# A change to a kernel

A Trainium2 kernel in Tile for eight cores. Each change is traced through the code before it is run; then its result is given, and at the end why.

## The inputs

From the reference program:

~~~python
D_MODEL = 1024
BATCH = 1
SEQ = 1024
DEPTH = 1
D_RNN = D_MODEL
RG_HEADS = 4
RG_BLOCK = D_RNN // RG_HEADS
RG_C = 8.0
CONV4_WIDTH = 4
D_CONV = D_MODEL
CONV3_WIDTH = 3
D_FF = ((8 * D_MODEL + 3 * 256 - 1) // (3 * 256)) * 256
PLE_DIM = 256
EPS = 1e-6
IN_SPLITS = (D_RNN, D_RNN, D_CONV, D_CONV, D_CONV, D_MODEL, D_MODEL)
W_IN = sum(IN_SPLITS)
IN_OFFSETS = tuple(int(v) for v in np.cumsum(IN_SPLITS)[:-1])
kernel_name = "hybrid_rglru_shortconv_block"
_drawn_inputs = setup_float32
def setup_float32(seed: int = 0) -> dict:
    key = jax.random.key(0)
    ks = jax.random.split(key, 20)
    def nrm(k, shape, fan_in):
        return jax.random.normal(k, shape, jnp.float32) * (fan_in ** -0.5)
    def gain(k, shape):
        return 1.0 + 0.05 * jax.random.normal(k, shape, jnp.float32)
    def bias(k, shape):
        return 0.02 * jax.random.normal(k, shape, jnp.float32)
    x = jax.random.normal(ks[0], (BATCH, SEQ, D_MODEL), jnp.float32)
    p = jax.random.normal(ks[1], (DEPTH, BATCH, SEQ, PLE_DIM), jnp.float32)
    g_mix = gain(ks[2], (DEPTH, D_MODEL))
    w_in = nrm(ks[3], (DEPTH, D_MODEL, W_IN), D_MODEL)
    conv4_w = nrm(ks[4], (DEPTH, CONV4_WIDTH, D_RNN), CONV4_WIDTH)
    conv4_b = bias(ks[5], (DEPTH, D_RNN))
    w_rg_r = nrm(ks[6], (DEPTH, RG_HEADS, RG_BLOCK, RG_BLOCK), RG_BLOCK)
    b_rg_r = bias(ks[7], (DEPTH, RG_HEADS, RG_BLOCK))
    w_rg_i = nrm(ks[8], (DEPTH, RG_HEADS, RG_BLOCK, RG_BLOCK), RG_BLOCK)
    b_rg_i = bias(ks[9], (DEPTH, RG_HEADS, RG_BLOCK))
    a_c = jax.random.uniform(ks[10], (DEPTH, D_RNN), jnp.float32, minval=0.9, maxval=0.999)
    a0 = a_c ** (1.0 / RG_C)
    lru_lambda = jnp.log(a0) - jnp.log1p(-a0)
    conv3_w = nrm(ks[11], (DEPTH, CONV3_WIDTH, D_CONV), CONV3_WIDTH)
    w_out = nrm(ks[12], (DEPTH, D_MODEL, D_MODEL), D_MODEL)
    g_ffn = gain(ks[13], (DEPTH, D_MODEL))
    w_gate_up = nrm(ks[14], (DEPTH, D_MODEL, 2 * D_FF), D_MODEL)
    w_down = nrm(ks[15], (DEPTH, D_FF, D_MODEL), D_FF)
    g_ple = gain(ks[16], (DEPTH, D_MODEL))
    w_ple_gate = nrm(ks[17], (DEPTH, D_MODEL, D_MODEL), D_MODEL)
    w_ple = nrm(ks[18], (DEPTH, PLE_DIM, D_MODEL), PLE_DIM)
    g_final = gain(ks[19], (D_MODEL,))
    return {"x": x, "p": p, "g_mix": g_mix, "w_in": w_in, "conv4_w": conv4_w,
            "conv4_b": conv4_b, "w_rg_r": w_rg_r, "b_rg_r": b_rg_r, "w_rg_i": w_rg_i,
            "b_rg_i": b_rg_i, "lru_lambda": lru_lambda, "conv3_w": conv3_w, "w_out": w_out,
            "g_ffn": g_ffn, "w_gate_up": w_gate_up, "w_down": w_down, "g_ple": g_ple,
            "w_ple_gate": w_ple_gate, "w_ple": w_ple, "g_final": g_final}
def setup_float32(seed=0):
    import zlib
    import numpy as np
    out = dict(_drawn_inputs(seed))
    spreads = {}
    factors = {'b_rg_r': 62.554, 'b_rg_i': 38.711, 'g_ple': 7.587}
    for name, (base, spread) in spreads.items():
        noise = np.random.default_rng([zlib.crc32(name.encode()), seed]).standard_normal(out[name].shape)
        drawn = base * np.exp(spread * noise) if base else spread * noise
        out[name] = __import__('jax').numpy.asarray(drawn.astype(out[name].dtype))
    for name, factor in factors.items():
        out[name] = (out[name] * factor).astype(out[name].dtype)
    return out
def setup_inputs():
    return {k: jnp.asarray(v).astype(jnp.bfloat16) for k, v in setup_float32(0).items()}
~~~

## The kernel

This version passes the check below.

~~~python
from contextlib import ExitStack
from concourse import mybir, bass
from concourse.masks import make_identity
from concourse.libnrt import PhysicalAddress, get_dma_mask_from_physical, logical_to_physical_core_id
from concourse.replica_groups import get_hbm_peer
BF = mybir.dt.bfloat16
F32 = mybir.dt.float32
ALU = mybir.AluOpType
ACT = mybir.ActivationFunctionType
ET = mybir.EngineType
EPS = 1e-6
GROUPS = [list(range(8))]
HALF = 512
TOK = 64
FFH = 1408
CHUNKS = ((0, 512), (512, 512), (1024, 384))
def input_shard_spec():
    own = ("core_a", "core_b", "hbm")
    return {
        "w_rg_r": (None, None, None, "hbm"),
        "w_rg_i": (None, None, None, "hbm"),
        "b_rg_r": (None, ("core_a", "core_b"), "hbm"),
        "b_rg_i": (None, ("core_a", "core_b"), "hbm"),
        "lru_lambda": (None, own),
        "w_down": (None, "hbm", None),
        "conv3_w": (None, None, own),
        "conv4_w": (None, None, own),
        "conv4_b": (None, own),
    }
def kernel(tc, ins, outs):
    nc = tc.nc
    pe, act, dve, pool, sp = nc.tensor, nc.scalar, nc.vector, nc.gpsimd, nc.sync
    pid = sp.partition_id()
    par = pid % 2
    oth = (pid // 2) * 2 + (pid + 1) % 2
    with ExitStack() as es:
        cpool = es.enter_context(tc.sbuf_pool(name="const", bufs=1))
        wpool = es.enter_context(tc.sbuf_pool(name="wts", bufs=1))
        spool = es.enter_context(tc.sbuf_pool(name="stream", bufs=2))
        psum = es.enter_context(tc.psum_pool(name="psum", bufs=1))
        es.enter_context(tc.manual_schedule(engines={ET.PE, ET.Activation, ET.SP, ET.DVE, ET.Pool}))
        def mm_tile(name):
            return psum.tile([128, 512], F32, name=name, tag="mm", bufs=4)
        def aux_tile(name):
            return psum.tile([128, 512], F32, name=name, tag="aux", bufs=2)
        def tp_f32(name):
            return psum.tile([128, 512], F32, name=name, tag="tp", bufs=2)
        def tp_tile(name, shape):
            return psum.tile(shape, BF, name=name, tag="tp", bufs=2)
        rowsA = cpool.tile([32, 128], BF, name="rowsA")
        dve.memset(rowsA[:], 0.0)
        rowsG = cpool.tile([8, 128], BF, name="rowsG")
        rowsC = cpool.tile([16, 128], BF, name="rowsC")
        dve.memset(rowsC[:], 0.0)
        expo = cpool.tile([128, 2], F32, name="expo")
        dve.memset(expo[:], -0.5)
        mone = cpool.tile([128, 1], F32, name="mone")
        dve.memset(mone[:], -1.0)
        ident = cpool.tile([128, 128], BF, name="ident")
        make_identity(nc, ident[:])
        pairs = {}
        for kf in (1, 4):
            pairs[kf] = cpool.tile([128, 128], F32, name=f"pair{kf}")
            dve.memset(pairs[kf][:], 0.0)
            for a in range(2):
                for b in range(2):
                    dve.tensor_scalar(pairs[kf][a * 64:(a + 1) * 64, b * 64:(b + 1) * 64],
                                      ident[a * 64:(a + 1) * 64, a * 64:(a + 1) * 64], kf / 1024, None, op0=ALU.mult)
        sel = []
        for a in range(2):
            sel.append(cpool.tile([128, 128], F32, name=f"sel{a}"))
            dve.memset(sel[a][:], 0.0)
            dve.tensor_copy(sel[a][:, a * 64:(a + 1) * 64], pairs[1][:, 0:64])
        wout = wpool.tile([128, 8, 1024], BF, name="wout")
        wgu = wpool.tile([128, 8, 2 * FFH], BF, name="wgu")
        wd = wpool.tile([128, 11, 1024], BF, name="wd")
        wpg = wpool.tile([128, 8, 1024], BF, name="wpg")
        wpl = wpool.tile([128, 2, 1024], BF, name="wpl")
        ppool = es.enter_context(ExitStack())
        p1 = ppool.enter_context(tc.sbuf_pool(name="p1", bufs=1))
        queue = []
        def ld(out, in_, limit=896 * 1024, after=None):
            q = sp.dma_start(out=out, in_=in_)
            ahead = 0
            for other, size in reversed(queue):
                if ahead + size > limit:
                    tc.add_manual_dep(
                        q.ins, other.ins.name,
                        mybir.DependencyInfo(mybir.DependencyClass.Sync, mybir.DependencyReason.DATA),
                        reason="bound the loads in flight")
                    break
                ahead += size
            if after is not None:
                tc.add_manual_dep(
                    q.ins, after.ins.name,
                    mybir.DependencyInfo(mybir.DependencyClass.Sync, mybir.DependencyReason.DATA),
                    reason="let a broadcast go first")
            size = 2
            for n in out.shape:
                size *= n
            queue.append((q, size))
        x_ap = ins["x"][0]
        xt = p1.tile([128, 1024], BF, name="xt")
        for s in range(2):
            ld(xt[s * TOK:(s + 1) * TOK, :], x_ap[bass.ds(pid * TOK + s * HALF, TOK), :])
        act.dma_start(out=rowsG[:], in_=ins["g_mix"][0].rearrange("(k p) -> k p", p=128))
        act.dma_start(out=rowsA[8:9, :], in_=ins["lru_lambda"][:, :])
        pool.dma_start(out=rowsA[9:13, :], in_=ins["conv4_w"][0])
        pool.dma_start(out=rowsA[13:14, :], in_=ins["conv4_b"][:, :])
        pool.dma_start(out=rowsA[14:17, :], in_=ins["conv3_w"][0])
        pool.dma_start(out=rowsA[17:18, :], in_=ins["b_rg_r"][0])
        pool.dma_start(out=rowsA[18:19, :], in_=ins["b_rg_i"][0])
        win = {}
        w_in = ins["w_in"][0].rearrange("(k p) c -> p k c", p=128)
        def load_win(name, blk, idx, after=None):
            win[name] = p1.tile([128, 8, 128], BF, name="win_" + name)
            ld(win[name][:], w_in[:, :, bass.ds(idx * 128 + blk * 1024, 128)], after=after)
        xs = []
        def load_xs(s):
            t = cpool.tile([128, 512], BF, name=f"xs{s}")
            for c in range(2):
                ld(t[c * 64:(c + 1) * 64, :],
                   x_ap[bass.ds(pid * TOK + s * HALF, TOK), c * 512:(c + 1) * 512])
            xs.append(t)
        load_win("Xw", 0, pid)
        load_win("C", 3, pid)
        xbuf = p1.tile([128, 3 + 1024], BF, name="xbuf")
        vbuf = p1.tile([128, 2 + 1024], BF, name="vbuf")
        for t, n in ((xbuf, 3), (vbuf, 2)):
            dve.memset(t[:, 0:n], 0.0)
        hzero = cpool.tile([128, 1], F32, name="hzero")
        dve.memset(hzero[:], 0.0)
        hprev = [hzero[:]]
        def ft(name):
            return p1.tile([128, 512], F32, name=name, tag="f", bufs=5)
        def bt(name):
            return p1.tile([128, 512], BF, name=name, tag="b", bufs=7)
        colsA = cpool.tile([128, 32], F32, name="colsA")
        colsC = cpool.tile([128, 16], F32, name="colsC")
        def columns(rows, cols, n):
            t = tp_tile("tpr", [128, n])
            pe.transpose(t[:], rows[:], ident[0:n, 0:n])
            dve.tensor_copy(cols[:], t[:])
        lam = colsA[:, 8:9]
        w4 = [colsA[:, 9 + i:10 + i] for i in range(4)]
        b4 = colsA[:, 13:14]
        w3 = [colsA[:, 14 + i:15 + i] for i in range(3)]
        hb = cpool.tile([128, 2], F32, name="hb")
        gcol = {"g_ffn": colsC[:, 0:8].rearrange("p (c j) -> p j c", c=2),
                "g_ple": colsC[:, 8:16].rearrange("p (c j) -> p j c", c=2)}
        lt = cpool.tile([128, 8], F32, name="lt")
        l2 = cpool.tile([128, 4], F32, name="l2")
        cc = cpool.tile([128, 2], F32, name="cc")
        def decay():
            act.activation(lt[:, 1:2], lam, ACT.Abs)
            act.activation(lt[:, 2:3], lt[:, 1:2], ACT.Exp, scale=-1.0)
            pool.tensor_scalar(lt[:, 3:4], lt[:, 2:3], 1.0, None, op0=ALU.add)
            act.activation(lt[:, 4:5], lt[:, 3:4], ACT.Ln)
            pool.tensor_scalar(lt[:, 5:6], lt[:, 3:4], -1.0, 1e-30, op0=ALU.add, op1=ALU.max)
            pool.tensor_tensor(lt[:, 6:7], lt[:, 5:6], mone[:], op=ALU.pow)
            pool.tensor_tensor(l2[:, 0:1], lt[:, 4:5], lt[:, 6:7], op=ALU.mult)
            pool.tensor_scalar(l2[:, 1:2], lt[:, 3:4], 1.0, None, op0=ALU.is_equal)
            pool.tensor_tensor(l2[:, 0:1], l2[:, 0:1], l2[:, 1:2], op=ALU.add)
            pool.tensor_tensor(l2[:, 2:3], l2[:, 0:1], lt[:, 2:3], op=ALU.mult)
            pool.tensor_scalar(l2[:, 3:4], lam, -1.0, 0.0, op0=ALU.mult, op1=ALU.max)
            pool.tensor_tensor(lt[:, 7:8], l2[:, 2:3], l2[:, 3:4], op=ALU.add)
            pool.tensor_scalar(cc[:, 0:1], lt[:, 7:8], -4.0, None, op0=ALU.mult)
            pool.tensor_scalar(cc[:, 1:2], lt[:, 7:8], 4.0, None, op0=ALU.mult)
        xT = [[p1.tile([128, 8, 4, TOK], BF, name=f"xT{h}{hf}") for hf in range(2)] for h in range(2)]
        xh = [[p1.tile([128, 4, TOK], BF, name=f"xh{h}{hf}") for hf in range(2)] for h in range(2)]
        def block(h, name, hfs=(0, 1), ps=None):
            ps = mm_tile("ps" + name) if ps is None else ps
            for hf in hfs:
                for k in range(4):
                    pe.matmul(ps[:], win[name][:, hf * 4 + k, :], xT[h][hf][:, :, k, :],
                              start=(hf == 0 and k == 0), stop=(hf == 1 and k == 3))
            return ps
        def conv4(h):
            lo = h * 512
            b = xbuf
            a0 = ft("cva")
            dve.tensor_scalar(a0[:], b[:, lo:lo + 512], w4[0], b4, op0=ALU.mult, op1=ALU.add)
            for j in range(1, 4):
                a1 = ft("cvb") if j < 3 else p1.tile([128, 512], BF, name="xc", tag="xc", bufs=2)
                dve.scalar_tensor_tensor(a1[:], b[:, lo + j:lo + j + 512], w4[j], a0[:], op0=ALU.mult, op1=ALU.add)
                a0 = a1
            return a0
        def entered(buffers, stream, sems=1):
            c = tc.collective(replica_groups=GROUPS, shared_outs=buffers, sems=sems, stream=stream)
            co = c.__enter__()
            return c, co, co.sems
        def pair_send(co, sem, *moves):
            for arm in tc.SwitchCoreId([ET.Pool], n=128):
                peer = get_hbm_peer(arm.pa)
                for out, in_ in moves:
                    co.remote_dma(out, in_, remote_sem=sem, pid=peer.peer_pid, routing_id=peer.peer_routing_id,
                                  dma_engine_mask=peer.peer_dma_mask)
            co.wait_inc(sem, 16 * len(moves), acquire=[out for out, _ in moves])
        hx = [cpool.tile([128, 2, 512], BF, name=f"hx{s}") for s in range(2)]
        sx = [cpool.tile([128, 2], F32, name=f"sx{s}") for s in range(2)]
        def hidden_moves(s):
            return [(t[s][:, 1, :] if t is hx else t[s][:, 1:2], t[s][:, 0, :] if t is hx else t[s][:, 0:1])
                    for t in (hx, sx)]
        mTs = {}
        scrap = cpool.tile([128, 1], F32, name="scrap")
        def preload(func):
            act.activation(scrap[:], hzero[:], func)
        def half(h, hook):
            lo = h * 512
            if h == 0:
                cx, co, rem, xco = first
            else:
                xco = p1.tile([128, 512], BF, name="xco", tag="xco", bufs=2)
                cx, co, (rem,) = entered([xco[:]], f"x{h}")
            if h == 0:
                ps, psC = block(h, "Xw", (0,)), block(h, "C", (0,))
                block(h, "Xw", (1,), ps)
            else:
                ps = block(h, "Xw")
            act.copy(xbuf[:, 3 + lo:3 + lo + 512], ps[:])
            xcw = conv4(h)
            hook("Xw0")
            pair_send(co, rem, (xco[:], xcw[:]))
            if h == 0:
                for hf in range(2):
                    co.wait_inc(sems0[3 + hf], share_n[1, hf], acquire=[xT[1][hf][:]])
            cx.__exit__(None, None, None)
            hook("Xw")
            psC = block(h, "C") if h else block(h, "C", (1,), psC)
            cC = bt("cC")
            act.copy(cC[:], psC[:])
            hook("C")
            psX = block(h, "X3")
            dve.tensor_tensor(vbuf[:, 2 + lo:2 + lo + 512], cC[:], psX[:], op=ALU.mult)
            s0 = p1.tile([128, 512], F32, name="s0", tag="s0", bufs=1)
            pool.tensor_scalar(s0[:], vbuf[:, lo:lo + 512], w3[0], None, op0=ALU.mult)
            s1 = p1.tile([128, 512], F32, name="s1", tag="s1", bufs=1)
            pool.tensor_scalar(s1[:], vbuf[:, lo + 1:lo + 513], w3[1], None, op0=ALU.mult)
            s2 = p1.tile([128, 512], F32, name="s2", tag="s2", bufs=1)
            pool.tensor_scalar(s2[:], vbuf[:, lo + 2:lo + 514], w3[2], None, op0=ALU.mult)
            pool.tensor_tensor(s2[:], s2[:], s1[:], op=ALU.add)
            pool.tensor_tensor(s2[:], s2[:], s0[:], op=ALU.add)
            hook("X3")
            mT = spool.tile([128, 8, TOK], BF, name="mT")
            cx, co, sems = entered([mT[:]] + [t for t, _ in hidden_moves(0)] * h, f"a{h}", sems=1 + h)
            rem = sems[0]
            psY = block(h, "Y")
            G = bt("G")
            act.activation(G[:], psY[:], ACT.Gelu_apprx_tanh)
            hook("Y")
            preload(ACT.Exp)
            if h == 0:
                psB = block(h, "B")
            pg = []
            for gi in range(2):
                pr_ = aux_tile("rg")
                pe.matmul(pr_[:], wrg[:, gi, 0, :], xcw[:], start=True, stop=False)
                pg.append(pr_)
            for gi in range(2):
                pe.matmul(pg[gi][:], wrg[:, gi, 1, :], xco[:], start=False, stop=True)
            if h == 1:
                psB = block(h, "B")
            tr = ft("tr")
            act.activation(tr[:], pg[0][:], ACT.Tanh, bias=hb[:, 0:1], scale=0.5)
            a = p1.tile([128, 512], F32, name="a", tag="a", bufs=1)
            act.activation(a[:], tr[:], ACT.Exp, bias=cc[:, 0:1], scale=cc[:, 0:1])
            th = ft("th")
            act.activation(th[:], tr[:], ACT.Tanh, bias=cc[:, 1:2], scale=cc[:, 1:2])
            ti = bt("ti")
            act.activation(ti[:], pg[1][:], ACT.Tanh, bias=hb[:, 1:2], scale=0.5)
            hook("rg", co, sems)
            a2 = ft("a2")
            dve.tensor_tensor(a2[:], a[:], a[:], op=ALU.mult)
            m2 = ft("m2")
            dve.scalar_tensor_tensor(m2[:], a2[:], 1.0, th[:], op0=ALU.add, op1=ALU.mult)
            mu = ft("mu")
            act.activation(mu[:], m2[:], ACT.Sqrt, scale=0.25)
            preload(ACT.Gelu_apprx_tanh)
            wi = ft("wi")
            dve.scalar_tensor_tensor(wi[:], ti[:], 1.0, xcw[:], op0=ALU.add, op1=ALU.mult)
            yc = bt("yc")
            dve.tensor_tensor(yc[:], s2[:], psB[:], op=ALU.mult)
            u = ft("u")
            dve.tensor_tensor(u[:], wi[:], mu[:], op=ALU.mult)
            hs = p1.tile([128, 512], F32, name="hs", tag="hs", bufs=1)
            dve.tensor_tensor_scan(hs[:], a[:], u[:], hprev[0], op0=ALU.mult, op1=ALU.add)
            if h == 0:
                hprev[0] = cpool.tile([128, 1], F32, name="hlast")[:]
                dve.tensor_copy(hprev[0], hs[:, 511:512])
            psR = block(h, "GR")
            tR = bt("tR")
            act.activation(tR[:], psR[:], ACT.Tanh, scale=0.5)
            hook("GR")
            psG = block(h, "GC")
            tG = bt("tG")
            act.activation(tG[:], psG[:], ACT.Tanh, scale=0.5)
            if h == 1:
                preload(ACT.Silu)
            hook("GC")
            gh = bt("gh")
            dve.tensor_tensor(gh[:], G[:], hs[:], op=ALU.mult)
            e1 = bt("e1")
            dve.scalar_tensor_tensor(e1[:], tR[:], 1.0, gh[:], op0=ALU.add, op1=ALU.mult)
            e2 = bt("e2")
            dve.scalar_tensor_tensor(e2[:], tG[:], 1.0, yc[:], op0=ALU.add, op1=ALU.mult)
            m = p1.tile([128, 512], BF, name="m", tag="m", bufs=2)
            dve.tensor_tensor(m[:], e1[:], e2[:], op=ALU.add)
            n = co.remote_dma_broadcast_einops(mT[:], m[:], remote_sem=rem,
                                               rearrange="R p (S t) -> S p R t", sizes=dict(S=8))
            co.wait_inc(rem, n, acquire=[mT[:]])
            cx.__exit__(None, None, None)
            mTs[h] = mT
        x1 = [spool.tile([128, 512], F32, name=f"x1_{s}", bufs=1) for s in range(2)]
        xb = [spool.tile([128, 512], BF, name=f"xb_{s}", bufs=1) for s in range(2)]
        r_ = {}
        hTs, aTs = {}, {}
        def stats_a(src, out):
            sq = spool.tile([128, 512], BF, name="sqs", tag="sqs", bufs=1)
            act.activation(sq[:], src[:], ACT.Square, accum_out=out)
        def stats_b(terms, k, name):
            me = cpool.tile([128, 1], F32, name=name + "m")
            r = cpool.tile([128, 1], F32, name=name)
            pm = tp_f32("pm")
            for j, (mat, t) in enumerate(terms):
                pe.matmul(pm[:, 0:1], mat[:], t, start=(j == 0), stop=(j == len(terms) - 1))
            dve.tensor_scalar(me[:], pm[:, 0:1], k * EPS, None, op0=ALU.add)
            pool.tensor_tensor(r[:], me[:], expo[:, 0:1], op=ALU.pow)
            return r[:]
        def rstd(terms, k, name):
            return stats_b([(pairs[k], t) for t in terms], k, name)
        def rstd_pair(s):
            return stats_b([(sel[a], sx[s][:, a:a + 1]) for a in range(2)], 1, f"rx{s}")
        def transposed(out, src, gains, js):
            n = len(js)
            tp = tp_tile("tph", [128, n, 2, TOK])
            for i, j in enumerate(js):
                pe.transpose(tp[:, i, :, :], src[:, j * 128:(j + 1) * 128], ident[:])
            sl = slice(js[0], js[0] + n)
            dve.tensor_tensor(out[:, sl, :, :], tp[:],
                              gains[:, sl, :].unsqueeze(3).to_broadcast([128, n, 2, TOK]), op=ALU.mult)
        def hidden_T(s):
            transposed(hx[s][:, 0, :].rearrange("p (j c t) -> p j c t", j=4, c=2), xb[s], gcol["g_ffn"],
                       (0, 1, 2, 3))
        def hidden_T2(s):
            hTs[s] = spool.tile([128, 4, 2, TOK], BF, name="hT", tag="hT", bufs=2)
            transposed(hTs[s][:], xb[s], gcol["g_ple"], (0, 1, 2, 3))
        def colmm(ps, k_pairs, ln=512):
            n = len(k_pairs)
            for i, (lhsT, ra, rb) in enumerate(k_pairs):
                pe.matmul(ps[0:64, :ln], lhsT, ra, start=(i == 0), stop=(i == n - 1))
                pe.matmul(ps[64:128, :ln], lhsT, rb, start=(i == 0), stop=(i == n - 1))
        sums = {}
        def w_out_stage(s):
            ps = mm_tile("pso")
            colmm(ps, [(mTs[s][:, k, :], wout[:, k, 0:512], wout[:, k, 512:1024]) for k in range(8)])
            dve.scalar_tensor_tensor(xb[s][:], ps[:], 0.5, xs[s][:], op0=ALU.mult, op1=ALU.add)
            dve.scalar_tensor_tensor(x1[s][:], ps[:], 0.5, xs[s][:], op0=ALU.mult, op1=ALU.add)
            stats_a(x1[s], sx[s][:, 0:1])
        pss = {}
        def gu_mm(s, ci, up, lo=0, hi=8):
            off, ln = CHUNKS[ci]
            base = FFH * up + off
            if lo == 0:
                pss[s, ci, up] = mm_tile("gu")
            for k in range(lo, hi):
                o = (k % 4 * 2 + k // 4) * TOK
                for a in range(2):
                    pe.matmul(pss[s, ci, up][a * 64:(a + 1) * 64, :ln], hx[s][:, a, o:o + TOK],
                              wgu[:, k, base:base + ln], start=(k == 0), stop=(k == 7))
        def gu_act(s, ci):
            ln = CHUNKS[ci][1]
            sl = late.tile([128, 512], BF, name="sl", tag="sl", bufs=2)
            act.activation(sl[:, :ln], pss[s, ci, 0][:, :ln], ACT.Silu, scale=r_[s])
            avs[s, ci] = late.tile([128, 512], BF, name="av", tag="av", bufs=3)
            dve.scalar_tensor_tensor(avs[s, ci][:, :ln], pss[s, ci, 1][:, :ln], r_[s], sl[:, :ln],
                                     op0=ALU.mult, op1=ALU.mult)
        def gu_chunk(s, ci):
            gu_mm(s, ci, 0)
            gu_mm(s, ci, 1)
            gu_act(s, ci)
        def act_T(s, ci):
            off, ln = CHUNKS[ci]
            nb = ln // 128
            tp = tp_tile("tpa", [128, 4, 128])
            for j in range(nb):
                pe.transpose(tp[:, j, :], avs[s, ci][:, j * 128:(j + 1) * 128], ident[:])
            j0 = off // 128
            dve.tensor_copy(aTs[s][:, j0:j0 + nb, :], tp[:, 0:nb, :])
        psd = {}
        def down(s, slot, lo=0, hi=11):
            if lo == 0:
                psd[s, slot] = aux_tile("psd")
            ps = psd[s, slot]
            for j in range(lo, hi):
                for c in range(2):
                    pe.matmul(ps[c * 64:(c + 1) * 64, :], aTs[s][:, j, slot * TOK:(slot + 1) * TOK],
                              wd[:, j, c * 512:(c + 1) * 512], start=(j == 0), stop=(j == 10 and slot == 1))
        def down_send(s):
            act.copy(ys[s][:], psd[s, 1][:])
            pair_send(co, sems[5 + s], (yr[s][:], ys[s][:]))
        def down_add(s):
            for c in range(2):
                pe.matmul(psd[s, 0][c * 64:(c + 1) * 64, :], ident[:, c * 64:(c + 1) * 64], yr[s][:],
                          start=False, stop=True)
            dve.tensor_tensor(xb[s][:], psd[s, 0][:], x1[s][:], op=ALU.add)
            dve.tensor_tensor(x1[s][:], psd[s, 0][:], x1[s][:], op=ALU.add)
            sums[s] = late.tile([128, 1], F32, name=f"sd{s}")
            stats_a(x1[s], sums[s][:])
        def ple_p(s):
            ps = mm_tile("psp")
            colmm(ps, [(pT[:, k, s, :], wpl[:, k, 0:512], wpl[:, k, 512:1024]) for k in range(2)])
            act.activation(pps[s][:], ps[:], ACT.Copy, scale=0.5)
        def ple_q(s, sl):
            pool.tensor_tensor(x1[s][:, sl], x1[s][:, sl], pps[s][:, sl], op=ALU.add)
        psz = {}
        PIECES = (slice(0, 320), slice(320, 512))
        def ple_mm(s, f):
            psz[s, f] = mm_tile("psz")
            sl = PIECES[f]
            for k in range(8):
                for c in range(2):
                    pe.matmul(psz[s, f][c * 64:(c + 1) * 64, 0:sl.stop - sl.start], hTs[s][:, k % 4, k // 4, :],
                              wpg[:, k, c * 512 + sl.start:c * 512 + sl.stop], start=(k == 0), stop=(k == 7))
        fin = {0: [], 1: []}
        def ple_act(s, f):
            sl = PIECES[f]
            act.activation(tgs[s][:, sl], psz[s, f][:, 0:sl.stop - sl.start], ACT.Tanh, scale=r_[s])
        def ple_dve(s, f):
            sl = PIECES[f]
            tg = tgs[s][:, sl]
            dve.tensor_tensor(tg, tg, pps[s][:, sl], op=ALU.mult)
            dve.tensor_tensor(x1[s][:, sl], tg, x1[s][:, sl], op=ALU.add)
            sq = spool.tile([128, 512], BF, name="sqs", tag="sqs", bufs=1)
            st = late.tile([128, 1], F32, name=f"st{s}{f}")
            act.activation(sq[:, sl], x1[s][:, sl], ACT.Square, accum_out=st[:])
            fin[s].append(st[:])
        def out_send(s, co, sems):
            ev = every[:, :, s * 512:(s + 1) * 512]
            for arm in tc.SwitchCoreId([ET.Pool], n=512):
                node, rank = arm.node_id_4, arm.logical % 8
                root = PhysicalAddress.from_phys(
                    logical_to_physical_core_id(arm.logical - rank, node), node_id=node)
                co.remote_dma(ev[:, rank, :], obs[s][:], remote_sem=sems[rank // 4], pid=root.pnc,
                              routing_id=root.rid,
                              dma_engine_mask=get_dma_mask_from_physical(arm.pa.phys, root.phys))
                if rank:
                    for sem, n in ((sems[0], 4), (sems[1], 2)):
                        for i in range(n):
                            co.remote_sem_update(sem, pid=arm.pa.pnc, routing_id=arm.pa.rid, dma_engine_mask=0xFFFF)
            for g, n in ((0, 64), (1, 32)):
                co.wait_inc(sems[g], n, acquire=[ev[:, g * 4:(g + 1) * 4, :]])
        def out_store(s):
            ev = every[:, :, s * 512:(s + 1) * 512]
            o_v = outs[0][0].rearrange("(s r t) (c f) -> s c t r f", s=2, r=8, c=2)
            for arm in tc.SwitchCoreId([ET.SP], n=512):
                if arm.logical % 8 == 0:
                    for g in range(2):
                        for c in range(2):
                            sp.dma_start(out=o_v[s, c][:, g * 4:(g + 1) * 4, :],
                                         in_=ev[c * 64:(c + 1) * 64, g * 4:(g + 1) * 4, :])
        warm = tp_tile("warm", [128, 128])
        preload(ACT.Exp)
        for i in range(52):
            pe.transpose(warm[:], ident[:], ident[:])
        xco0 = p1.tile([128, 512], BF, name="xco", tag="xco", bufs=2)
        cx0, co0, sems0 = entered([xco0[:]] + [xT[h][hf][:] for h in range(2) for hf in range(2)], "x0", sems=5)
        ms = p1.tile([128, 2], F32, name="ms")
        me = p1.tile([128, 1], F32, name="me0")
        rs = p1.tile([128, 1], F32, name="rs0")
        xn = p1.tile([128, 1024], BF, name="xn")
        act.activation(xn[:, 0:512], xt[:, 0:512], ACT.Square, scale=1.0 / 32, accum_out=ms[:, 0:1])
        dve.scalar_tensor_tensor(xn[:, 512:1024], xt[:, 512:1024], 1.0 / 1024, xt[:, 512:1024],
                                 op0=ALU.mult, op1=ALU.mult, accum_out=ms[:, 1:2])
        dve.scalar_tensor_tensor(me[:], ms[:, 0:1], EPS, ms[:, 1:2], op0=ALU.add, op1=ALU.add)
        pool.tensor_tensor(rs[:], me[:], expo[:, 0:1], op=ALU.pow)
        colsG = cpool.tile([128, 8], F32, name="colsG")
        colt = aux_tile("colt")[:].bitcast(BF)[:, 0:8]
        pe.transpose(colt, rowsG[:], ident[0:8, 0:8])
        dve.tensor_copy(colsG[:], colt)
        for i in range(6):
            pe.transpose(warm[:], ident[:], ident[:])
        tps = []
        for hf in range(2):
            cs = slice(hf * 512, (hf + 1) * 512)
            dve.tensor_scalar(xn[:, cs], xt[:, cs], rs[:], None, op0=ALU.mult)
            tps.append(psum.tile([128, 4, 2, TOK], BF, name="tpx", tag="mm", bufs=4))
            for kk in range(4):
                pe.transpose(tps[hf][:, kk, :, :], xn[:, cs.start + kk * 128:cs.start + (kk + 1) * 128], ident[:])
        share_n = {}
        def share_ev(h, hf):
            return dve.tensor_tensor(xh[h][hf][:], tps[hf][:, :, h, :],
                                     colsG[:, hf * 4:hf * 4 + 4].unsqueeze(2).to_broadcast([128, 4, TOK]), op=ALU.mult)
        def share_send(h, hf):
            share_n[h, hf] = co0.remote_dma_broadcast_einops(
                xT[h][hf][:].rearrange("p r k t -> p r (k t)"), xh[h][hf][:].rearrange("p k t -> p (k t)"),
                remote_sem=sems0[1 + h * 2 + hf], repeat="R p f -> S p R f")
        gate = share_ev(0, 0)
        share_send(0, 0)
        share_ev(0, 1)
        share_send(0, 1)
        columns(rowsA, colsA, 32)
        dve.tensor_scalar(hb[:], colsA[:, 17:19], 0.5, None, op0=ALU.mult)
        for i in range(48):
            pe.transpose(warm[:], ident[:], ident[:])
        load_win("X3", 4, pid, after=gate)
        load_win("Y", 1, pid)
        load_win("B", 2, pid)
        wrg = p1.tile([128, 2, 2, 128], BF, name="wrg")
        for gi, nm in enumerate(("w_rg_r", "w_rg_i")):
            flat = ins[nm][0].rearrange("h i j -> (h i) j")
            ld(wrg[:, gi, 0, :], flat[bass.ds(pid * 128, 128), :])
            ld(wrg[:, gi, 1, :], flat[bass.ds(oth * 128, 128), :])
        load_win("GR", 5, pid)
        load_win("GC", 6, pid)
        load_xs(0)
        load_xs(1)
        w_out_v = ins["w_out"][0].rearrange("(k p) c -> p k c", p=128)
        for q in range(8):
            ld(wout[:, q, :], w_out_v[:, q, :])
        pr = cpool.tile([128, 256], BF, name="pr")
        for s in range(2):
            ld(pr[s * 64:(s + 1) * 64, :], ins["p"][0, 0][bass.ds(pid * TOK + s * HALF, TOK), :])
        wgu_v = ins["w_gate_up"][0].rearrange("(k p) c -> p k c", p=128)
        for off, ln in CHUNKS:
            for up in range(2):
                for kh in range(4):
                    sl = slice(kh * 2, kh * 2 + 2)
                    ld(wgu[:, sl, up * FFH + off:up * FFH + off + ln],
                       wgu_v[:, sl, bass.ds(par * FFH + (up * 2 * FFH + off), ln)])
        wd_v = ins["w_down"][0].rearrange("(k p) c -> p k c", p=128)
        for q in range(11):
            ld(wd[:, q, :], wd_v[:, q, :])
        ld(wpl[:], ins["w_ple"][0].rearrange("(k p) c -> p k c", p=128))
        wpg_v = ins["w_ple_gate"][0].rearrange("(k p) c -> p k c", p=128)
        for q in range(8):
            ld(wpg[:, q, :], wpg_v[:, q, :])
        gfin = cpool.tile([128, 512], BF, name="gfin")
        for c in range(2):
            ld(gfin[c * 64:(c + 1) * 64, :], ins["g_final"][c * 512:(c + 1) * 512].partition_broadcast(64))
        for hf in range(2):
            share_ev(1, hf)
            co0.wait_inc(sems0[1 + hf], share_n[0, hf], acquire=[xT[0][hf][:]])
        for hf in range(2):
            share_send(1, hf)
        decay()
        pool.dma_start(out=rowsC[0:8, :], in_=ins["g_ffn"][0].rearrange("(k p) -> k p", p=128))
        pool.dma_start(out=rowsC[8:16, :], in_=ins["g_ple"][0].rearrange("(k p) -> k p", p=128))
        first = (cx0, co0, sems0[0], xco0)
        def hook0(at, *_):
            pass
        def hook1(at, co=None, sems=None):
            if at == "C":
                columns(rowsC, colsC, 16)
            elif at == "Y":
                w_out_stage(0)
            elif at == "rg":
                hidden_T(0)
                pair_send(co, sems[1], *hidden_moves(0))
            elif at == "GC":
                r_[0] = rstd_pair(0)
        half(0, hook0)
        half(1, hook1)
        ppool.close()
        late = es.enter_context(tc.sbuf_pool(name="late", bufs=1, reuse_waits="tile"))
        avs = {}
        aTs = [late.tile([128, 11, 128], BF, name=f"aT{s}") for s in range(2)]
        ys = [late.tile([128, 512], BF, name=f"ys{s}") for s in range(2)]
        yr = [late.tile([128, 512], BF, name=f"yr{s}") for s in range(2)]
        every = late.tile([128, 8, 1024], BF, name="every")
        pT = late.tile([128, 2, 2, TOK], BF, name="pT")
        tgs = [late.tile([128, 512], F32, name="tg")] * 2
        pps = [late.tile([128, 512], F32, name=f"pp{s}") for s in range(2)]
        obs = [late.tile([128, 512], BF, name=f"ob{s}") for s in range(2)]
        cx, co, sems = entered([every[:], hx[1][:, 1, :], sx[1][:, 1:2], yr[0][:], yr[1][:]], "o", sems=7)
        gu_chunk(0, 0)
        gu_chunk(0, 1)
        w_out_stage(1)
        act_T(0, 0)
        gu_mm(0, 2, 0)
        gu_mm(0, 2, 1, 0, 4)
        hidden_T(1)
        pair_send(co, sems[4], *hidden_moves(1))
        gu_mm(0, 2, 1, 4, 8)
        gu_act(0, 2)
        act_T(0, 1)
        tpp = tp_tile("tpp", [128, 2, 2, TOK])
        for k in range(2):
            pe.transpose(tpp[:, k, :, :], pr[:, k * 128:(k + 1) * 128], ident[:])
        dve.tensor_copy(pT[:], tpp[:])
        ALL = slice(0, 512)
        down(0, 1, 0, 8)
        act_T(0, 2)
        down(0, 1, 8, 11)
        down_send(0)
        down(0, 0)
        r_[1] = rstd_pair(1)
        gu_chunk(1, 0)
        down_add(0)
        gu_chunk(1, 1)
        act_T(1, 0)
        hidden_T2(0)
        ple_p(0)
        ple_q(0, ALL)
        gu_chunk(1, 2)
        act_T(1, 1)
        ple_p(1)
        down(1, 1, 0, 8)
        act_T(1, 2)
        down(1, 1, 8, 11)
        down_send(1)
        r_[0] = rstd([sums[0][:]], 4, "h0")
        down(1, 0)
        down_add(1)
        ple_mm(0, 0)
        ple_act(0, 0)
        hidden_T2(1)
        ple_q(1, ALL)
        ple_dve(0, 0)
        ple_mm(0, 1)
        ple_act(0, 1)
        r_[1] = rstd([sums[1][:]], 4, "h1")
        ple_dve(0, 1)
        ple_mm(1, 0)
        ple_act(1, 0)
        rf0 = rstd(fin[0], 1, "rf0")
        dve.scalar_tensor_tensor(obs[0][:], x1[0][:], rf0, gfin[:], op0=ALU.mult, op1=ALU.mult)
        out_send(0, co, sems[0:2])
        ple_dve(1, 0)
        sl = PIECES[0]
        pool.tensor_tensor(x1[1][:, sl], x1[1][:, sl], gfin[:, sl], op=ALU.mult)
        ple_mm(1, 1)
        ple_act(1, 1)
        ple_dve(1, 1)
        sl = PIECES[1]
        pool.tensor_tensor(x1[1][:, sl], x1[1][:, sl], gfin[:, sl], op=ALU.mult)
        rf1 = rstd(fin[1], 1, "rf1")
        dve.tensor_scalar(obs[1][:], x1[1][:], rf1, None, op0=ALU.mult)
        out_send(1, co, sems[2:4])
        cx.__exit__(None, None, None)
        out_store(0)
        out_store(1)
~~~

## The check

Each version is built for the chip and then run in the instruction-level simulator with its race detector on. The run must end, and the outputs must be finite and agree with the reference within bounds. A version can fail by a data race, a semaphore race, a deadlock, NaN or inf, wrong values, a read of memory that it has not written, or a refusal by the build. The simulator fills memory that was never written with NaN and refuses most reads of bytes that still belong to an earlier tile. Tile gives a tile its slot at its first write; tiles of one tag take their slots in the order in which the code first writes them, while other ready work may be reordered; a deadlock over slots is found when the kernel is built.

## Change 1, to the kernel above

~~~diff
--- before.py
+++ after.py
@@ -249,8 +249,14 @@
             act.activation(G[:], psY[:], ACT.Gelu_apprx_tanh)
             hook("Y")
             preload(ACT.Exp)
+            def gate_R():
+                psR = block(h, "GR")
+                tR = bt("tR")
+                act.activation(tR[:], psR[:], ACT.Tanh, scale=0.5)
+                return tR
             if h == 0:
                 psB = block(h, "B")
+                tR = gate_R()
             pg = []
             for gi in range(2):
                 pr_ = aux_tile("rg")
@@ -287,10 +293,8 @@
             if h == 0:
                 hprev[0] = cpool.tile([128, 1], F32, name="hlast")[:]
                 dve.tensor_copy(hprev[0], hs[:, 511:512])
-            psR = block(h, "GR")
-            tR = bt("tR")
-            act.activation(tR[:], psR[:], ACT.Tanh, scale=0.5)
-            hook("GR")
+            if h == 1:
+                tR = gate_R()
             psG = block(h, "GC")
             tG = bt("tG")
             act.activation(tG[:], psG[:], ACT.Tanh, scale=0.5)
@@ -413,27 +417,30 @@
         def ple_q(s, sl):
             pool.tensor_tensor(x1[s][:, sl], x1[s][:, sl], pps[s][:, sl], op=ALU.add)
         psz = {}
-        PIECES = (slice(0, 320), slice(320, 512))
+        PIECES = ((slice(0, 256), slice(256, 512)), (slice(0, 320), slice(320, 512)))
         def ple_mm(s, f):
             psz[s, f] = mm_tile("psz")
-            sl = PIECES[f]
+            sl = PIECES[s][f]
             for k in range(8):
                 for c in range(2):
                     pe.matmul(psz[s, f][c * 64:(c + 1) * 64, 0:sl.stop - sl.start], hTs[s][:, k % 4, k // 4, :],
                               wpg[:, k, c * 512 + sl.start:c * 512 + sl.stop], start=(k == 0), stop=(k == 7))
         fin = {0: [], 1: []}
         def ple_act(s, f):
-            sl = PIECES[f]
+            sl = PIECES[s][f]
             act.activation(tgs[s][:, sl], psz[s, f][:, 0:sl.stop - sl.start], ACT.Tanh, scale=r_[s])
         def ple_dve(s, f):
-            sl = PIECES[f]
+            sl = PIECES[s][f]
             tg = tgs[s][:, sl]
             dve.tensor_tensor(tg, tg, pps[s][:, sl], op=ALU.mult)
             dve.tensor_tensor(x1[s][:, sl], tg, x1[s][:, sl], op=ALU.add)
+        def ple_sq(s, f):
+            sl = PIECES[s][f]
             sq = spool.tile([128, 512], BF, name="sqs", tag="sqs", bufs=1)
             st = late.tile([128, 1], F32, name=f"st{s}{f}")
             act.activation(sq[:, sl], x1[s][:, sl], ACT.Square, accum_out=st[:])
             fin[s].append(st[:])
+            pool.tensor_tensor(x1[s][:, sl], x1[s][:, sl], gfin[:, sl], op=ALU.mult)
         def out_send(s, co, sems):
             ev = every[:, :, s * 512:(s + 1) * 512]
             for arm in tc.SwitchCoreId([ET.Pool], n=512):
@@ -568,7 +575,7 @@
         yr = [late.tile([128, 512], BF, name=f"yr{s}") for s in range(2)]
         every = late.tile([128, 8, 1024], BF, name="every")
         pT = late.tile([128, 2, 2, TOK], BF, name="pT")
-        tgs = [late.tile([128, 512], F32, name="tg")] * 2
+        tgs = [late.tile([128, 512], F32, name=f"tg{s}") for s in range(2)]
         pps = [late.tile([128, 512], F32, name=f"pp{s}") for s in range(2)]
         obs = [late.tile([128, 512], BF, name=f"ob{s}") for s in range(2)]
         cx, co, sems = entered([every[:], hx[1][:, 1, :], sx[1][:, 1:2], yr[0][:], yr[1][:]], "o", sems=7)
@@ -588,9 +595,9 @@
             pe.transpose(tpp[:, k, :, :], pr[:, k * 128:(k + 1) * 128], ident[:])
         dve.tensor_copy(pT[:], tpp[:])
         ALL = slice(0, 512)
-        down(0, 1, 0, 8)
+        down(0, 1, 0, 4)
         act_T(0, 2)
-        down(0, 1, 8, 11)
+        down(0, 1, 4, 11)
         down_send(0)
         down(0, 0)
         r_[1] = rstd_pair(1)
@@ -603,36 +610,36 @@
         ple_q(0, ALL)
         gu_chunk(1, 2)
         act_T(1, 1)
-        ple_p(1)
-        down(1, 1, 0, 8)
+        r_[0] = rstd([sums[0][:]], 4, "h0")
+        ple_mm(0, 0)
+        ple_act(0, 0)
+        down(1, 1, 0, 4)
         act_T(1, 2)
-        down(1, 1, 8, 11)
+        down(1, 1, 4, 11)
         down_send(1)
-        r_[0] = rstd([sums[0][:]], 4, "h0")
+        ple_dve(0, 0)
+        ple_sq(0, 0)
         down(1, 0)
         down_add(1)
-        ple_mm(0, 0)
-        ple_act(0, 0)
-        hidden_T2(1)
-        ple_q(1, ALL)
-        ple_dve(0, 0)
         ple_mm(0, 1)
         ple_act(0, 1)
+        ple_q(1, ALL)
+        hidden_T2(1)
+        ple_p(1)
+        ple_dve(0, 1)
         r_[1] = rstd([sums[1][:]], 4, "h1")
-        ple_dve(0, 1)
+        ple_sq(0, 1)
         ple_mm(1, 0)
         ple_act(1, 0)
         rf0 = rstd(fin[0], 1, "rf0")
-        dve.scalar_tensor_tensor(obs[0][:], x1[0][:], rf0, gfin[:], op0=ALU.mult, op1=ALU.mult)
+        dve.tensor_scalar(obs[0][:], x1[0][:], rf0, None, op0=ALU.mult)
         out_send(0, co, sems[0:2])
         ple_dve(1, 0)
-        sl = PIECES[0]
-        pool.tensor_tensor(x1[1][:, sl], x1[1][:, sl], gfin[:, sl], op=ALU.mult)
         ple_mm(1, 1)
         ple_act(1, 1)
+        ple_sq(1, 0)
         ple_dve(1, 1)
-        sl = PIECES[1]
-        pool.tensor_tensor(x1[1][:, sl], x1[1][:, sl], gfin[:, sl], op=ALU.mult)
+        ple_sq(1, 1)
         rf1 = rstd(fin[1], 1, "rf1")
         dve.tensor_scalar(obs[1][:], x1[1][:], rf1, None, op0=ALU.mult)
         out_send(1, co, sems[2:4])
~~~

### Trace

1. Hunks in order.
 - `half`: `gate_R` wraps block "GR", tile `tR` (tag "b", bufs=7) and its Tanh. Half 0 calls it after `psB`, half 1 at the old place. `hook("GR")` goes.
 - `PIECES` becomes indexed by s. s=0 splits at 256, s=1 at 320.
 - `ple_dve` loses its Square part to the new `ple_sq`, which also multiplies `x1[s][:, sl]` by `gfin` on Pool.
 - `tgs` becomes two F32 tiles.
 - `down(0, 1, ...)` is split at 4 instead of 8, and likewise `down(1, 1, ...)`.
 - Tail: `r_[0] = rstd(...)`, `ple_mm(0, 0)` and `ple_act(0, 0)` go up ahead of `down(1, 1)`. `ple_p(1)` goes down behind `ple_q(1, ALL)` and `hidden_T2(1)`. `obs[0]` becomes a `tensor_scalar`.

2. `gate_R`, half 0, tag "mm" (4 slots). First writes are Xw 0, C 1, X3 2, Y 3, B 0, GR 1, GC 2. The "rg" tiles between them are tag "aux", so the mm order is what it was. Does GR find slot 1 free? Its last reader is `act.copy(cC[:], psC[:])`, issued earlier and dependent on nothing later. GC takes slot 2, last read by the DVE product into `vbuf`, also earlier. No cycle.

3. Tag "b", half 0. New order: cC 0, G 1, tR 2, ti 3, yc 4, tG 5, gh 6, e1 0, e2 3. Slot 0 was cC, read by the `vbuf` product. Slot 3 was ti, last read by `wi`, which precedes e2 on DVE. In half 1, cC takes slot 1, whose G was last read by `gh` of half 0, and G takes the slot of tR or of gh, both last read by e1 of half 0. All these readers are in half 0, ahead of the new writers.

4. Does block "GR" wait for a load that waits on later work? `load_win("GR", 5, pid)` is issued after `wrg` on the SP queue, and its manual dependencies name earlier loads and `gate` only. It needs nothing from the rg matmuls. PE may stall there, but not for ever. The `tR` name used by e1 is bound in both branches. `hook("GR")` matched no branch of `hook1`, so no wait went with it.

5. `PIECES[s][f]`. For s=0, both pieces are 256 columns. `psz[s, f][..., 0:256]` lies in one 2 KiB bank (256 × 4 = 1024 bytes), and the two slices cover 0 to 512 exactly. For s=1, 320 + 192 = 512. Every remaining use, in `ple_mm`, `ple_act`, `ple_dve` and `ple_sq`, has the s index. The two deleted main-line uses `sl = PIECES[0]` and `sl = PIECES[1]` leave no stale one.

6. `ple_sq`: ACT reads `x1[s][:, sl]` for the Square, then Pool overwrites the same columns with the product. Is the sum of squares taken before the gain? The Square is written first in the code, so Pool's write is a write after read that Tile's tracking orders. `gfin` is [128, 512] BF in SBUF and `x1` is SBUF, so Pool touches no PSUM. For s=0 the old `obs[0]` was x1 · rf0 · gfin. The new one is (x1 · gfin) · rf0 once both `ple_sq(0, 0)` and `ple_sq(0, 1)` have run, and both precede it. For s=1 the pieces were already scaled on Pool. Each piece is scaled once. Values agree up to rounding.

7. `tgs`: one more 2048-byte tile in "late". That pool opens after `ppool.close()`. "late" totals: aT 5632, ys 2048, yr 2048, every 16384, pT 512, tg 4096, pps 4096, ob 2048, sl 2048, av 3072, about 42 KB. The closed p1 held at least win 14336, xT 16384, f 10240 and b 7168, which is 48128 bytes. The growth fits.

8. `down(0, 1, 0, 4)` reads `aTs[0][:, 0:4]`, written by `act_T(0, 0)`. `down(0, 1, 4, 11)` follows `act_T(0, 1)` (blocks 4 to 7) and `act_T(0, 2)` (8 to 10). Start is at j=0, and slot 1 stops at j=10. For s=1 the same: `act_T(1, 0)`, then `act_T(1, 1)`, both before `down(1, 1, 4, 11)`. In between, `ple_mm(0, 0)` uses tag "mm" while psd is tag "aux". The Trainium skill says that `first_mm` clears bits over a bank, and these are different banks.

9. The early `r_[0] = rstd([sums[0][:]], 4, "h0")`: `sums[0]` comes from `down_add(0)`, which precedes `gu_chunk(1, 1)`. The old `r_[0]` was last used in `gu_act(0, 2)`, already issued. `ple_mm(0, 0)` reads `hTs[0]`, written by `hidden_T2(0)` earlier. `ple_dve(0, 0)` reads `pps[0]`, written by `ple_p(0)`, and `x1[0]` after `ple_q(0, ALL)`. All written first.

10. The s=1 chain. Who writes `pps[1]` before its first read? Before the change the order was `ple_p(1)`, `down(1, 1, 0, 8)`, ..., `ple_q(1, ALL)`. After the change the lines read `ple_q(1, ALL)`, `hidden_T2(1)`, `ple_p(1)`. The only writer of `pps[1]` is in `ple_p`: `act.activation(pps[s][:], ps[:], ACT.Copy, scale=0.5)`. The first reader is now in `ple_q`: `pool.tensor_tensor(x1[s][:, sl], x1[s][:, sl], pps[s][:, sl], op=ALU.add)`. With s=1 and `ALL`, that is all 512 columns, 2048 bytes per partition.

11. Could another line fill it? `pps` is made as `late.tile(...)` with names pp0 and pp1, and the list comprehension writes nothing. `ple_p(0)` writes pp0 only. The other uses, in `ple_dve(1, f)`, are reads. No memset exists.

12. Could scheduling put the write first? Tile derives dependencies from the traced order. The read is traced first, so the later ACT write is a write after read and must follow it. On Pool the instruction also stands before `ple_sq(0, 1)` and the later rstd `pow`. No edge makes it wait for `ple_p(1)`. So the read precedes the write on every schedule.

13. What does the read meet? "late" reuses space freed by p1, so pp1's bytes may hold an earlier p1 tile or may never have been written. As the slot is given at the first write, at the read the tile holds no data of its own. Either way it is a read of unwritten or foreign bytes. With NaN fill the sum in `x1[1]` would also be NaN, but the read itself comes before that.

14. The rest: `hidden_T2(1)` needs only `xb[1]`, written by `down_add(1)`. `ple_mm(1, 0)` follows it. The send semaphores and `out_send` counts are untouched.

15. Weighing: steps 2 to 9 and 14 close, and `ple_sq`'s gain order is sound. The one fault, certain on every schedule, is `ple_q(1, ALL)` reading `pps[1]` ahead of `ple_p(1)`. The forecast is a refused read of memory that the kernel has not written under that tile. NaN in the output is the second form, and a complaint by the build over a tile with no slot is the third.

Verdict before the run: it reads memory that it has not written, or goes out of bounds (chance of passing: 2 in 100).

### Result

The version read memory that it had not written, or went out of bounds.

~~~text
concourse.bass_interp.WorkerFailure: Worker process crashed during simulation: 1 (exit code 1), 2 (exit code 1)
Worker 1 raised RuntimeError: Attempt to read data for sbuf tensor pp1_1283 (id: 136) accessed memory that's potentially conflicting with
- xn_254 (line 477, id: 54)
- win_X3_337 (line 116, id: 56)
(The other workers' errors are in this exception's `raised`, and on stderr.)
~~~

## Trying a fix

Step 10 found this fault. The message's sbuf tensor pp1_1283 (id 136) is `pps[1]`, read by `ple_q(1, ALL)` before `ple_p(1)` writes it; its bytes still belong to p1's xn_254 (id 54) and win_X3_337 (id 56), as step 13 foresaw.

~~~diff
--- before.py
+++ after.py
@@ -624,7 +624,7 @@
         ple_mm(0, 1)
         ple_act(0, 1)
+        ple_p(1)
         ple_q(1, ALL)
         hidden_T2(1)
-        ple_p(1)
         ple_dve(0, 1)
         r_[1] = rstd([sums[1][:]], 4, "h1")
~~~

`ple_p(1)` now fills all 512 columns of `pps[1]` before `ple_q(1, ALL)` reads them. It still stands between `ple_mm(0, 1)` and `ple_mm(1, 0)`, so the order of the "mm" tiles is unchanged, and `pT` and `wpl` need nothing later. No tile or byte is added. The remaining risk is a second fault in the moved gates or the new `ple_sq` that the crash hid; none shows in the code. Chance of passing: 90 in 100.

The patched version passed the check.

The run confirms that `ple_p(1)` ahead of `ple_q(1, ALL)` ends the refusal and that the gates, `PIECES` and `ple_sq` pass beside it; the patched version was not run on a chip. The patch cures the fault and keeps `ple_p(1)` behind `down_add(1)`. It gives up only its place behind `hidden_T2(1)`, whose transposes now follow its matmuls on PE. Moving `ple_q(1, ALL)` below `ple_p(1)` would mend the same order.

## Why change 1 failed

The rule, from the check's description, is that the simulator refuses most reads of bytes that still belong to an earlier tile. Dependencies follow the order in which the code states the accesses, so a write stated after its read cannot supply it. Before the change, `ple_p(1)` stood ahead of `down(1, 1, 0, 8)`, and that order protected the addend.

A chip would be harmed too, by the code (not run): Pool would add whatever the earlier tiles left there into `x1[1]`, which goes on through `ple_dve`, the Square and `obs[1]`. The right addend would arrive too late for that sum.

The trace in hindsight. The forecast was right. Step 10 decided it, and step 11 excluded another writer.

Step 2, "First writes are Xw 0, C 1": two `tpx` tiles of tag "mm" come first, so counted in turn Xw is third, in slot 2, and GR takes slot 3. GR still follows C, so its conclusion stands.

Step 4, "its manual dependencies name earlier loads and `gate` only": `load_win("GR", 5, pid)` passes no `after`, so the load of GR names an earlier load alone; `gate` is named by the load of X3. The conclusion stands.

Step 14, "`hidden_T2(1)` needs only `xb[1]`": it also reads `ident` and `gcol["g_ple"]`, both written earlier.

The message settles the alternatives of steps 13 and 15: the bytes were foreign, left to earlier p1 tiles, and the read was refused in simulation, not by the build. The NaN there was conditional and was not shown. The patched version passed with the rest of the change in place, which agrees with step 15 that this was the one fault.

To carry over. When a change moves a producing helper among its consumers, check for each tile that the helper's write still comes before the first read in code order, since dependencies follow that order and cannot supply a write stated later.
